# A change to a kernel

A Trainium2 kernel in raw Bass. Each change is traced through the code before it is run; then its result is given, and at the end why.

## The inputs

From the reference program:

~~~python
D_MODEL = 1024
BATCH = 1
SEQ = 128
DEPTH = 2
DEC_BATCH = 1
DEC_SEQ = 512
PAST_LEN = 256
GRID_W = 64
Q_BLOCK = 128
ROPE_THETA = 10000.0
EPS = 1e-6
N_MOD = 6
HEAD_DIM = 64
MIX_W = D_MODEL
MLA_HEADS = 6
MLA_NOPE = 32
MLA_ROPE = 32
MLA_V = 64
KV_RANK = 128
GQA_HEADS = 6
GQA_KV_HEADS = 2
GQA_GROUP = GQA_HEADS // GQA_KV_HEADS
DIFF_HEADS = 4
DIFF_QK = 32
DIFF_V = 64
MLA_W = MLA_HEADS * MLA_V
GQA_W = GQA_HEADS * HEAD_DIM
DIFF_W = DIFF_HEADS * DIFF_V
IN_SIZES = (MLA_HEADS * (MLA_NOPE + MLA_ROPE), KV_RANK, MLA_ROPE,
            GQA_HEADS * HEAD_DIM, GQA_KV_HEADS * HEAD_DIM, GQA_KV_HEADS * HEAD_DIM,
            DIFF_HEADS * 2 * DIFF_QK, DIFF_HEADS * 2 * DIFF_QK, DIFF_HEADS * DIFF_V)
IN_COLS = sum(IN_SIZES)
N_GROUPS = 4
EXPERTS_PER_GROUP = 4
N_EXPERTS = N_GROUPS * EXPERTS_PER_GROUP
TOP_K = 2
D_FF_EXPERT = 256
kernel_name = 'hybrid_diffusion_prefix_trunk_step'
~~~

The reference program's inputs, by name, type and shape:

~~~text
x_prompt: float32 [1, 128, 1024]
x_sample: float32 [1, 512, 1024]
c: float32 [1, 1024]
cache_mla_ckv: float32 [1, 2, 256, 128]
cache_mla_krope: float32 [1, 2, 256, 32]
cache_gqa_k: float32 [1, 2, 256, 2, 64]
cache_gqa_v: float32 [1, 2, 256, 2, 64]
cache_diff_k: float32 [1, 2, 256, 4, 2, 32]
cache_diff_v: float32 [1, 2, 256, 4, 64]
c_ctx: float32 [1024]
norm1_g: float32 [2, 1024]
norm2_g: float32 [2, 1024]
w_mod: float32 [2, 1024, 6144]
b_mod: float32 [2, 6144]
w_in: float32 [2, 1024, 1952]
mla_kv_norm_g: float32 [2, 128]
mla_w_uk: float32 [2, 128, 6, 32]
mla_w_uv: float32 [2, 128, 6, 64]
gqa_q_norm_g: float32 [2, 64]
gqa_k_norm_g: float32 [2, 64]
diff_lambda: float32 [2, 4, 32]
diff_norm_g: float32 [2, 64]
w_out: float32 [2, 1024, 1024]
moe_w_group: float32 [2, 1024, 4]
moe_b_group: float32 [2, 4]
moe_w_router: float32 [2, 1024, 16]
moe_b_router: float32 [2, 16]
moe_w_gate: float32 [2, 16, 1024, 256]
moe_w_up: float32 [2, 16, 1024, 256]
moe_w_down: float32 [2, 16, 256, 1024]
final_norm_g: float32 [1024]
~~~

## The kernel

This version passes the check below. Parts that the changes do not touch are left out, as marked.

~~~python
from contextlib import ExitStack, nullcontext
import numpy as np
import concourse.bass as bass
from concourse import mybir
F32 = mybir.dt.float32
I32 = mybir.dt.int32
BF16 = mybir.dt.bfloat16
ALU = mybir.AluOpType
ACT = mybir.ActivationFunctionType
AX = mybir.AxisListType
P = 128
D = 1024
KC = D // P
DEPTH = 2
T_CTX, T_LAT, PAST = 128, 512, 256
NT = (T_CTX + T_LAT) // P
# ... lines 17 to 22 left out
NE, NGRP, EPG = 16, 4, 4
# ... lines 24 to 26 left out
N_ET = ((N_PAIR + NE * HALF) // HALF - 1 + 1) // 2
# ... lines 28 to 33 stand in the diff
PACK = ((("k_tok", 2 * 640), ("wuk", 3 * P), ("wuv", 384)),
        (("n1col", KC), ("b1col", 2 * KC), ("kv_g", RANK), ("qn_g", 64), ("kn_g", 64)),
        (("df_col", 1), ("lam_in", 128), ("lconst", 8), ("w_rt", KC * 20), ("n2col", KC), ("b_rt", 20)))
NU = 2 + NT
KCOL = [0, 128, 768, 256, 384, 512, 640]
SEEN = [0, 1, 3, 4, 5, 6]
KEYS = NU * P
# ... lines 41 to 58 left out
RING = 4
N_MOD = 12
# ... lines 61 to 69 left out
LATE = (2, 3, 0, 1)
# ... lines 71 to 74 left out
def step_tables():
    at = [LATE[x % RING] for x in range(NE)] + [0]
# ... lines 77 to 100 left out
USE_CUM = [16 * sum({"moe": 0, "out": 4}.get(v[0], 1) for v in USES[:g + 1] if v[3] == u[3])
           for g, u in enumerate(USES)]
def trunk(nc, a, o):
    def scratch(name, shape, dt=F32):
# ... lines 105 to 110 stand in the diff
        def sb(name, cols, dt=F32):
            return ctx.enter_context(nc.sbuf_tensor(name, [P, cols], dt))
        def sem(name):
            return ctx.enter_context(nc.semaphore(name))
        x = sb("x", NT * D)
        hT_region = sb("hT_region", KC * NT * P)
        ring = sb("ring", RING * 4096)
        arena = sb("arena", 6 * KEYS + NU * 768 + NT * D)
        qT = sb("qT", 2 * D)
        work = sb("work", 3072)
        pack = sb("pack", sum(n for group in PACK for _, n in group))
        part, at = {}, 0
# ... lines 123 to 125 left out
        k_tok, wuk, wuv = part["k_tok"], part["wuk"], part["wuv"]
        n1col, b1col, kv_g, qn_g, kn_g = (part[k] for k in ("n1col", "b1col", "kv_g", "qn_g", "kn_g"))
        df_col, lam_in, lconst, w_rt, n2col, b_rt = (
            part[k] for k in ("df_col", "lam_in", "lconst", "w_rt", "n2col", "b_rt"))
        ckvT = sb("ckvT", P)
        ident = sb("ident", P)
        ones = sb("ones", P)
        tri = sb("tri", P, BF16)
# ... lines 134 to 139 stand in the diff
        silu_c = sb("silu_c", KC * 2)
        modrow = sb("modrow", 2 * 512)
        modcol = sb("modcol", 2 * 2 * KC)
# ... lines 143 to 148 left out
        desc = sb("desc", 4)
# ... lines 150 to 152 left out
        lane = sb("lane", P)
# ... lines 154 to 161 left out
        ps = ctx.enter_context(nc.psum_tensor("ps", [P, 8, 512], F32))
# ... lines 163 to 175 left out
        q_tok = [arena[:, Q0 + t * D:Q0 + (t + 1) * D] for t in range(NT)]
        gate1c, gate1l = arena[:, 1024:2048], arena[:, 0:1024]
        b2b = arena[:, 2048:4096].rearrange("p (k n) -> p k n", k=2)
# ... lines 179 to 181 left out
        last_scaled = q_tok[4]
# ... lines 183 to 192 left out
        pr = [[ring[:, 3 * 4096 + 768 * (2 * s + k):3 * 4096 + 768 * (2 * s + k + 1)] for k in range(2)]
              for s in range(2)] + [[ring[:, 4 * 4096 - 1024:4 * 4096 - 256], q_tok[0][:, 0:768]]]
# ... lines 195 to 200 stand in the diff
        h2 = work[:, 1024:2048]
        rt_part = work[:, 2432:2560]
# ... lines 203 to 213 stand in the diff
        cols2T = ps[:, 1, 384:416]
        sum2 = ps[:, 1, 416:456]
        xo_tmp = work[:, 2048:2432]
        logits = work[:, 2944:3044].rearrange("p (t n) -> p t n", t=NT)
# ... lines 218 to 224 left out
        lam4 = small[:, 86:90]
        lam = small[:, 90:91]
        neglam = small[:, 91:92]
        ss2, rs2 = small[:, 104:109], small[:, 109:114]
        ssf, rsf = small[:, 114:119], small[:, 119:124]
        fac, negh = small[:, 39:55], small[:, 55:71]
# ... lines 231 to 271 left out
        s_bcast = sem("s_bcast")
# ... lines 273 to 283 left out
        s_hout = sem("s_hout")
# ... lines 285 to 288 left out
        x_final = sem("x_final")
# ... lines 290 to 297 stand in the diff
        ss1_ready = sem("ss1_ready")
# ... lines 299 to 321 left out
        pt_evac = [sem(f"pt_evac{b}") for b in range(3)]
        pv_done = sem("pv_done")
        o_evac = sem("o_evac")
        sq_ready = sem("sq_ready")
# ... lines 326 to 335 stand in the diff
        rs2_ready = sem("rs2_ready")
        h2_ready = sem("h2_ready")
# ... lines 338 to 343 left out
        lg_ready = sem("lg_ready")
        r_sub = sem("r_sub")
        r_exp = sem("r_exp")
        r_mask = sem("r_mask")
# ... lines 348 to 372 left out
        def units_before(l, t, u, b):
            return l * (NUT if b == 0 else NUT - N_U) + (t * N_U + u if b == 0 else max(t - 1, 0) * N_U + (u if t else 0))
# ... lines 375 to 407 left out
        def rt(n, base=arena):
            v = base[:, RT[0]:RT[0] + n]
            RT[0] += n
            return v
        def v3(v, n):
            return v.rearrange("p (t n) -> p t n", n=n)
# ... lines 414 to 423 stand in the diff
        r_lane, r_tile = rt(2 * NT).bitcast(I32), rt(2 * NT).bitcast(I32)
        r_sl, r_row, r_ex = rt(2 * NT), rt(N_ET), rt(1)
# ... lines 426 to 432 stand in the diff
        pair_ids = hT_region[:, 2560:2560 + 2 * NT * N_ET].bitcast(BF16).rearrange("p (k j i) -> p k j i", j=2, i=N_ET)
        weight_parts = arena[:, 2048:2048 + 3 * NT * N_ET].bitcast(BF16).rearrange("p (k j i) -> p k j i", j=3, i=N_ET)
        place_hot = hT_region[:, 3072:3072 + NT * P].bitcast(BF16).rearrange("p (k n) -> p k n", n=P)
        def small_load(eng, l, k):
            at = sum(n for group in PACK[:k] for _, n in group)
# ... lines 438 to 440 left out
        def _(sp):
            for k, src in enumerate((a["c_ctx"], a["c"][0])):
                sp.dma_start(cond[:, k * KC:(k + 1) * KC], src.rearrange("(p c) -> p c", c=KC)).then_inc(s_cond, 16)
# ... lines 444 to 474 left out
            def down_of(l, e):
                if e >= RING:
                    sp.wait_ge(dn_done[l], steps_of(l, e - RING))
                at = DN0 + 2048 * LATE[e % RING]
# ... lines 479 to 490 left out
            def first_experts(l):
                if l + 1 < DEPTH:
                    at = (l + 1) * N_MOD
# ... lines 494 to 567 left out
        def _(pool):
            dma = pool.dma_start
# ... lines 570 to 636 left out
            for l in range(DEPTH):
                for k in range(2):
                    dma(mod_rows[l, k], a["b_mod"][l]).then_inc(s_once, 16)
            for l in range(DEPTH):
# ... lines 641 to 648 left out
                def squares(t):
# ... lines 650 to 652 left out
                    pool.tensor_tensor(sq.rearrange("p (c n) -> p c n", c=2), oT[:, 6:8, t * P:(t + 1) * P],
                                       oT[:, 6:8, t * P:(t + 1) * P], ALU.mult).then_inc(sq_ready, 1)
                def factors(t):
# ... lines 656 to 659 left out
                    rsqrt(msv[:], msv[:], 4).then_inc(eps_in, 1)
# ... lines 661 to 666 stand in the diff
                    pool.wait_ge(s_rowout[k], 128 * (l + 1))
                def rows(dst, j, landed):
                    for k in range(2):
                        dma(dst[:, k, :], row_b(mod_rows[l, k, j * D:(j + 1) * D], D)).then_inc(landed, 16)
                for t in range(NT - 1):
                    if t == 2:
                        pool.wait_ge(qt_done, l * 2 * NT + 8)
                        for k in range(2):
                            dma(col2rows[2 * KC * k:2 * KC * (k + 1), :],
                                mod_rows[l, k, 3 * D:5 * D].rearrange("(r p) -> r p", p=P)).then_inc(s_col2, 16)
                        rows(a2b, 4, s_a2)
# ... lines 678 to 683 stand in the diff
                pool.wait_ge(s_ctxout, l * 96 + 96)
# ... lines 685 to 690 stand in the diff
                dma(gate2c, row_b(mod_rows[l, 0, 5 * D:6 * D], D)).then_inc(s_gate2, 16)
                def h2_store(t):
                    pool.wait_ge(h2_ready, l * NT + t + 1)
                    dma(h_rows[(1 + t) * P:(2 + t) * P, :], h2).then_inc(s_hout, 16)
                def x_store(t):
# ... lines 696 to 701 stand in the diff
                    if t == NT - 1:
                        rsqrt(rs2[:, t:t + 1], ss2[:, t:t + 1], 1, ss2b).then_inc(rs2_ready, 1)
# ... lines 704 to 713 stand in the diff
                    with if_used(pool, i):
# ... lines 715 to 723 left out
                for i in range(N_ET):
# ... lines 725 to 737 left out
                    if i == 1:
                        if l + 1 < DEPTH:
                            pool.wait_ge(modT_done, 2 * l + 4)
                        dma(gate2l, row_b(mod_rows[l, 1, 5 * D:6 * D], D)).then_inc(s_gate2, 16)
                    if i == 3 and l + 1 == DEPTH:
                        dma(gain_f, row_b(a["final_norm_g"], D)).then_inc(s_once, 16)
# ... lines 744 to 757 left out
            pool.wait_ge(s_ctxout, DEPTH * 96)
# ... lines 759 to 765 stand in the diff
                    act.wait_ge(s_rowout[1 if j < MOD_FIRST else 0], 128 * l)
                for h, rows_ in enumerate(mod_quarters(j)):
                    last = act.activation(rows_, ps[32 * h:32 * h + 2, mod_bank(j), mod_cols(j)], ACT.Copy)
# ... lines 769 to 780 left out
            def key_copies_a(l, u):
# ... lines 782 to 784 left out
                act.activation(kT[:, 3:6, KCOL[u]:KCOL[u] + P],
                               ps[:, 4, 128:512].rearrange("p (j n) -> p j n", j=3),
                               ACT.Copy).then_inc(kA_evac, 1)
# ... lines 788 to 809 left out
            for l in range(DEPTH):
                def hT_copy(t):
                    act.wait_ge(hT_done, l * 2 * NT + 2 * t + 2)
                    act.wait_ge(a1_ready, l + 1)
                    for q in range(4):
                        c = 4 + q
                        k = min(t, 1)
                        last = act.activation(hT[:, c, t * P:(t + 1) * P], ps[:, hT_bank(t, 1), q * P:(q + 1) * P],
                                              ACT.Identity, bias=mod_c[:, 0, k, c:c + 1],
                                              scale=mod_c[:, 1, k, c:c + 1])
                    last.then_inc(hT_evac, 1)
                def z_copies(t):
                    act.wait_ge(z_used_d, l * 4 * NT + 4 * t + 1)
                    act.activation(q_tok[t][:, 0:384].rearrange("p (h n) -> p h n", h=HM)[:, :, 0:32],
                                   ps[:, 0, 0:384].rearrange("p (h n) -> p h n", h=HM)[:, :, 0:32],
                                   ACT.Copy).then_inc(z_used_a, 1)
                    act.wait_ge(z_used_d, l * 4 * NT + 4 * t + 3)
                    act.activation(V[:, 2 + t, 384:512], ps[:, 2, 128:256], ACT.Copy).then_inc(z_used_a, 1)
                def z_copy_last(t):
                    act.wait_ge(z_used_d, l * 4 * NT + 4 * t + 4)
                    act.activation(V[:, 2 + t, 512:768], ps[:, 3, 256:512], ACT.Copy).then_inc(z_used_a, 1)
# ... lines 831 to 842 left out
                    z_copy_last(t)
# ... lines 844 to 851 stand in the diff
# ... lines 852 to 860 left out
                def probsT(k, b):
# ... lines 862 to 864 left out
                    act.wait_ge(pt_done[b], units_before(l, t, u, b) + 1)
                    if t * N_U + u >= 2:
                        act.wait_ge(pv_done, l * NUT + t * N_U + u - 1)
                    if t == 0:
                        act.activation(to.rearrange("p (a n) -> p a n", a=2)[:, :, 0:P],
                                       ps[:, 4, 0:2 * P].rearrange("p (a n) -> p a n", a=2),
                                       ACT.Copy).then_inc(pt_evac[0], 1)
# ... lines 872 to 907 left out
                def x2T_copy(t):
# ... lines 909 to 911 left out
                    act.activation(x2T[:, 4:8, :], ps[:, 7, :].rearrange("p (c n) -> p c n", c=4),
                                   ACT.Copy).then_inc(x2T_evac_a, 1)
                def part_copy(t):
# ... lines 915 to 917 left out
                    act.activation(rt_part, ps[:, 6, 0:P], ACT.Copy).then_inc(rp_evac, 1)
# ... lines 919 to 923 left out
                act.activation(x2T[:, 3:6, :], ps[:, 5, 0:384].rearrange("p (c n) -> p c n", c=3),
# ... lines 925 to 937 stand in the diff
                        if i >= 2:
                            act.wait_ge(gu_done[l], i - 1)
                        act.activation(hgT[i % 2][:, 4:8, :], ps[:, 1, :].rearrange("p (c n) -> p c n", c=4),
                                       ACT.Copy).then_inc(gt_evac_a[l], 1)
# ... lines 942 to 975 left out
# ... lines 976 to 987 stand in the diff
                dve.wait_ge(rs1_ready, DEPTH * NT + t + 1)
                stt(x_t[t], x_t[t], rsf[:, t:t + 1], gain_f, ALU.mult, ALU.mult).then_inc(f_out, 1)
            for l in range(DEPTH):
# ... lines 991 to 1000 left out
                def norm_x(t):
                    dve.wait_ge(rs1_ready, l * NT + t + 1)
                    ts(xn[t % 2], x_t[t], rs1[:, t:t + 1], None, ALU.mult).then_inc(xn_ready, 1)
# ... lines 1004 to 1010 left out
                def rotate(t, src, H, w, outs):
# ... lines 1012 to 1015 left out
                    S = rope_s[:, 0:n].rearrange("p (h k w) -> p h k w", h=H, k=2)
                    s4 = src.rearrange("p h (k w) -> p h k w", k=2)
                    tt(C, s4, cos.unsqueeze(1).unsqueeze(1).to_broadcast([P, H, 2, w]), ALU.mult)
                    first = tt(S, s4, sin.unsqueeze(1).unsqueeze(1).to_broadcast([P, H, 2, w]), ALU.mult)
# ... lines 1020 to 1108 left out
                lp = lam_in[:].rearrange("p (a k n) -> p a k n", a=2, k=2)
# ... lines 1110 to 1117 stand in the diff
                ts(neglam, lam, lconst[:, 0:1], -1.0, ALU.add, ALU.mult)
                dve.drain()
                def query_copy(t):
                    dve.wait_ge(qt_done, l * 2 * NT + 2 * t + 1)
                    cp(qT[:, (t % 2) * D:(t % 2) * D + 512], ps[:, 4, :]).then_inc(qt_evac_d, 1)
                def row_max(k, m):
# ... lines 1124 to 1126 left out
                    if t == 0:
                        i_, o_ = ps[:, 2 * m, 0:P], pr[k % 3][m][:, 0:P]
                    else:
                        i_ = ps[:, 2 * m:2 * m + 2, 0:384]
                        o_ = pr[k % 3][m].rearrange("p (a n) -> p a n", a=2)
                    ts(o_, i_, -pair_of(p)[4], None, ALU.mult, ALU.min, accum_out=col).then_inc(m_ready, 1)
# ... lines 1133 to 1143 left out
                def difference(k):
# ... lines 1145 to 1154 left out
                    if p in (6, 8):
                        to = dbuf if t else dctx
                        if p == 8:
                            dve.wait_ge(pt_done[min(t, 1)], units_before(l, t, 6, min(t, 1)) + 1)
                        elif t >= 2:
                            dve.wait_ge(pt_done[1], units_before(l, t - 1, 7, 1) + 1)
# ... lines 1161 to 1163 left out
                    stt(to, p2, coef[:, 1:2], p1, ALU.mult, ALU.add).then_inc(d_ready, 1)
                def mean_squares(t):
# ... lines 1166 to 1187 stand in the diff
                    dve.drain()
                    stt(a2col, col2[:, :, 1, :], 1.0, n2col.unsqueeze(1).to_broadcast([P, 2, KC]), ALU.add, ALU.mult)
                    dve.drain()
                    w = w_rt[:].rearrange("p (c n) -> p c n", c=KC)
                    if l == 0:
# ... lines 1193 to 1198 stand in the diff
                        dve.drain()
                        tt(prod2, w, col2[:, q, 0, :].unsqueeze(1).to_broadcast([P, 20, KC]), ALU.mult)
# ... lines 1201 to 1203 left out
                def mixer_bias():
                    dve.wait_ge(sum2_done, l + 1)
                    tt(b_rt2, sum2.rearrange("p (k n) -> p k n", k=2),
                       b_rt[:].unsqueeze(1).to_broadcast([P, 2, 20]), ALU.add).then_inc(sum2_used, 1)
# ... lines 1208 to 1211 left out
                for k in range(NP + 1):
                    t, p = divmod(k, N_PR)
                    if k < NP:
# ... lines 1215 to 1220 stand in the diff
                            mixer_shifts()
# ... lines 1222 to 1228 left out
                        probsT(k - 2)
# ... lines 1230 to 1235 stand in the diff
                            query_copy(t + 1)
# ... lines 1237 to 1250 left out
                def mixer_in(t):
# ... lines 1252 to 1258 stand in the diff
                    dve.drain()
# ... lines 1260 to 1268 stand in the diff
                        dve.wait_ge(rp_done, l * (NT - 1) + t)
                    cp(x2T[:, 0:4, :], ps[:, 6, :].rearrange("p (c n) -> p c n", c=4)).then_inc(x2T_evac_d, 1)
                def last_copy(n):
                    c0, c1, at = ((0, 3, 4), None, (6, 8, 7))[n]
# ... lines 1273 to 1276 left out
                def logits_in(t):
                    dve.wait_ge(rt_done, l * NT + t + 1)
                    dve.wait_ge(rs2_ready, l * NT + t + 1)
                    stt(logits[:, t, :], rt_sum if t + 1 < NT else ps[:, 6, 0:20], rs2[:, t:t + 1], b_rt2[:, min(t, 1), :], ALU.mult, ALU.add
                        ).then_inc(lg_ready, 1)
                for t in range(NT):
                    if t == 0:
                        mean_squares(NT - 1)
                    x_add(t, 0)
# ... lines 1286 to 1293 stand in the diff
                        scale_last(0, WO_COLS[2][0])
# ... lines 1295 to 1299 left out
                scale_last(*WO_COLS[2])
# ... lines 1301 to 1355 stand in the diff
                dve.wait_ge(r_ranked, l + 1)
                tt(v3(r_add, NE), ps[:, 5, 0:NT * NE].rearrange("p (t e) -> p t e", e=NE),
                   r_lim.unsqueeze(1).to_broadcast([P, NT, NE]), ALU.is_ge)
# ... lines 1359 to 1362 left out
                tt(v3(r_rank, NE), ps[:, 5, 0:NT * NE].rearrange("p (t e) -> p t e", e=NE),
                   r_excl.unsqueeze(1).to_broadcast([P, NT, NE]), ALU.add)
                dve.drain()
                tt(a4, r_par.unsqueeze(1).unsqueeze(3).to_broadcast([P, NT, NE // 2, 2]), a4, ALU.mult)
# ... lines 1367 to 1377 stand in the diff
                tiles = iota_t[:, 0:N_ET].unsqueeze(1).to_broadcast([P, 2 * NT, N_ET])
                cp(slots_i[:], r_sl)
# ... lines 1380 to 1390 left out
                for k in range(2):
                    one = slice(k * NT, (k + 1) * NT)
                    tt(place_hot[:, one, :], r_lane[:, one].unsqueeze(2).to_broadcast([P, NT, P]),
                       lane[:].unsqueeze(1).to_broadcast([P, NT, P]), ALU.is_equal).then_inc(r_hot, 1)
# ... lines 1395 to 1404 left out
                stt(idx[:], r_row, float(P), w_slot[:], ALU.mult, ALU.add).then_inc(idx_ready, 1)
# ... lines 1406 to 1408 left out
                tt(by_n, by_step[steps], ended.unsqueeze(1).to_broadcast([N_ET, N_TAB, 2 * NE]), ALU.mult)
                ts(experts_i[row, EI_DONE:EI_DONE + NE], r_ends[row, :], P.bit_length() - 1, None, ALU.arith_shift_right)
                ts(experts_i[row, EI_USED:EI_USED + 1], r_ends[row, NE - 1:NE], P.bit_length() - 1, None,
# ... lines 1412 to 1420 stand in the diff
                ts(experts_i[row, EI_RING:EI_RING + N_ET], a_, 4096.0, 4096.0 * LATE[0], ALU.mult, ALU.add)
                ts(experts_i[row, EI_ARENA:EI_ARENA + N_ET], a_, 2048.0, DN0 + 2048.0 * LATE[0], ALU.mult, ALU.add)
# ... lines 1423 to 1428 stand in the diff
                dve.reciprocal(rout_w[:, 0:NT], r_den)
# ... lines 1430 to 1503 left out
        def _(pe):
            mm = pe.matmul
            def tr(out, in_):
                return pe.transpose(out, in_, ident[:])
            pe.sem_inc(k2_done, 1)
# ... lines 1509 to 1515 stand in the diff
                pe.wait_ge(w_landed[USES[g][3]], USE_CUM[g])
# ... lines 1517 to 1531 left out
            def mod_T(l):
# ... lines 1533 to 1535 left out
                for j in range(2):
                    if j == 1:
                        pe.wait_ge(modT_done, 2 * l + 1)
                    for c in range(KC):
                        at = 2 * (KC * j + c)
# ... lines 1541 to 1571 left out
            for l in range(DEPTH):
# ... lines 1573 to 1671 left out
                def probsT(k):
# ... lines 1673 to 1680 left out
                    pe.wait_ge(pt_evac[0], units_before(l, t, u, 0))
# ... lines 1682 to 1688 left out
                    for b in range(3):
                        if b >= 1:
                            pe.wait_ge(pt_evac[b], units_before(l, t, u, b))
                        if p == 7 and b < 2 and t + 1 < NT:
                            pe.wait_ge((qt_evac_d, qt_evac_a)[b], l * NT + t + 2)
# ... lines 1694 to 1700 stand in the diff
                        last.then_inc(pt_done[b], 1)
                def values(k):
# ... lines 1703 to 1705 left out
                    pe.wait_ge(pt_evac[0], units_before(l, t, u, 0) + 1)
                    if t >= 1:
                        pe.wait_ge(pt_evac[1], units_before(l, t, u, 1) + 1)
                        pe.wait_ge(pt_evac[2], units_before(l, t, u, 2) + 1)
# ... lines 1710 to 1720 left out
                def square_sums(t):
                    pe.wait_ge(sq_ready, l * NT + t + 1)
                    pe.wait_ge(pt_evac[2], units_before(l, t + 1, 6, 2) if t + 1 < NT else (l + 1) * (NUT - N_U))
                    for c in range(2):
                        last = mm(ps[:, 6, 2 * c:2 * c + 2], sq[:, c * P:(c + 1) * P], sel64[:],
                                  start=True, stop=True)
# ... lines 1727 to 1740 stand in the diff
                pe.wait_ge(z_used_a, (l + 1) * (3 * NT))
# ... lines 1742 to 1744 left out
                for k in range(NP + 3):
# ... lines 1746 to 1756 left out
                    if k < N_PR and mod_of_step(k) is not None:
# ... lines 1758 to 1764 stand in the diff
                            pe.wait_ge(pt_evac[0], units_before(l, t, 6, 0))
                            if t >= 1:
                                pe.wait_ge(pt_evac[1], units_before(l, t, 6, 1))
# ... lines 1768 to 1770 left out
                def out_block(t, b):
# ... lines 1772 to 1778 left out
                    pe.wait_ge(oT_ready, l * NT + t + 1)
# ... lines 1780 to 1813 left out
                def last_T(n):
                    c0, c1, at = ((0, 3, 4), (3, 6, 5), (6, 8, 7))[n]
# ... lines 1816 to 1857 left out
                for t in range(NT):
                    at, one = ps[:, 5, NE * t:NE * (t + 1)], r_Mb[:, NE * t:NE * (t + 1)]
# ... lines 1860 to 2015 left out
def _packs(g):
# ... lines 2017 to 2021 left out
    k_tok = np.zeros((DEPTH, P, 2, 640), np.float32)
# ... lines 2023 to 2056 left out
~~~

## The check

Each version is built for the chip and then run in the instruction-level simulator with its race detector on. The run must end, and the outputs must be finite and agree with the reference within bounds. A version can fail by a data race, a semaphore race, a deadlock, NaN or inf, wrong values, a read of memory that it has not written, or a refusal by the build. The simulator fills memory that was never written with NaN and refuses most reads of bytes that still belong to an earlier tile.

## Change 1, to the kernel above

~~~diff
--- before.py
+++ after.py
@@ -28,6 +28,7 @@
 N_HALF = 2 * N_ET
 N_TAB = 3
 ROUND_HALF = float(2 ** 23 * HALF)
+TINY = 2.0 ** -126
 MIN_ET = -(-N_PAIR // P)
 EI_RING, EI_ARENA, EI_FORM, EI_LAST, EI_DONE = (N_ET * k for k in range(5))
 EI_USED = EI_DONE + NE
@@ -105,6 +106,7 @@
         return nc.dram_tensor(name, shape, dt).ap()
     mod_rows = scratch("mod_rows", (DEPTH, 2, 6 * D))
     h_rows = scratch("h_rows", (P + NT * P, D))
+    fac_rows = scratch("fac_rows", (DEPTH, NT, 16, P))
     x_rows = [scratch(f"x_rows{l}", (P + NT * P, D)) for l in range(DEPTH)]
     ctx = ExitStack()
     with ctx:
@@ -134,6 +136,7 @@
         ones_b = sb("ones_b", P, BF16)
         rope = sb("rope", NT * 96)
         sel64 = sb("sel64", 2)
+        above = sb("above", EPG * EPG)
         fold = sb("fold", 20)
         cond = sb("cond", KC * 2)
         cond_e = sb("cond_e", KC * 2)
@@ -195,6 +198,9 @@
         prT = [work[:, 1536 * s:1536 * (s + 1)] for s in range(2)]
         dbuf = modrow[:, 0:768]
         dctx = ckvT[:]
+        facT = ckvT[0:16, :]
+        def factors_of(t):
+            return pack[:, D:2 * D].rearrange("p (c n) -> p c n", c=KC)
         sq = modrow[:, 768:1024]
         oT = hT
         x2T = work[:, 0:1024].rearrange("p (c n) -> p c n", c=KC)
@@ -203,11 +209,11 @@
         rt_sum = ps[:, 6, 128:148]
         junk2 = qT[:, D:2 * D]
         col2rows = k_tok[0:4 * KC, 256:256 + P]
-        w_rt2 = [v.rearrange("p (c n) -> p c n", c=KC) for v in (k_tok[:, 384:544], k_tok[:, 896:1056])]
-        w_rt32 = [[k_tok[:, at + 20 * c:at + 20 * c + 32] for c in range(KC)] for at in (384, 896)]
+        w_rt2 = [v.rearrange("p (c n) -> p c n", c=KC) for v in (k_tok[:, 384:544], k_tok[:, 616:776])]
+        w_rt32 = [[k_tok[:, at + 20 * c:at + 20 * c + 32] for c in range(KC)] for at in (384, 616)]
         b_rt2 = k_tok[:, 544:584].rearrange("p (k n) -> p k n", k=2)
-        prod2 = k_tok[:, 1056:1216].rearrange("p (n c) -> p n c", c=KC)
-        part2 = k_tok[:, 1216:1256]
+        prod2 = k_tok[:, 776:936].rearrange("p (n c) -> p n c", c=KC)
+        part2 = k_tok[:, 936:976]
         a2col = small[:, 124:140].rearrange("p (k c) -> p k c", k=2)
         ss2b = small[:, 79:80]
         col2 = k_tok[:, 584:616].rearrange("p (k j c) -> p k j c", k=2, j=2)
@@ -290,8 +296,8 @@
         s_once = sem("s_once")
         s_yleft = sem("s_yleft")
         c_const = sem("c_const")
-        c_cond = sem("c_cond")
-        c_e = sem("c_e")
+        small_in = sem("small_in")
+        exp_small = sem("exp_small")
         mod_done = sem("mod_done")
         mod_evac = sem("mod_evac")
         a1_ready = sem("a1_ready")
@@ -326,10 +332,11 @@
         ms_done = sem("ms_done")
         ms_used = sem("ms_used")
         fac_ready = sem("fac_ready")
+        fT_copied = sem("fT_copied")
+        s_fout = sem("s_fout")
+        s_fin = sem("s_fin")
         r_done = sem("r_done")
         oT_ready = sem("oT_ready")
-        lam_s = sem("lam_s")
-        lam_e = sem("lam_e")
         wo_done = sem("wo_done")
         xo_done = sem("xo_done")
         ss2_ready = sem("ss2_ready")
@@ -414,10 +421,11 @@
         def v4(v):
             return v.rearrange("p (t g e) -> p t g e", t=NT, g=NGRP)
         r_gm, r_gs, r_gex, r_gtop = rt(5), rt(20), rt(20), rt(5)
-        r_t1, r_t2, r_t3, r_og = rt(20), rt(20), rt(5), rt(20)
-        r_sel, r_es, r_m1, r_m2, r_o1, r_o2 = rt(80), rt(20), rt(5), rt(5), rt(20), rt(20)
-        r_es2, r_d, r_ex2, r_den = rt(20), rt(5), rt(5), rt(5)
-        r_O1, r_O2 = rt(80), rt(80)
+        r_place, r_first, r_second = rt(100), rt(100), rt(100)
+        r_sel, r_m = rt(160), rt(10)
+        r_d, r_ex2, r_den = rt(5), rt(5), rt(5)
+        r_O = rt(160)
+        r_O1, r_O2 = r_O[:, 0:80], r_O[:, 80:160]
         r_rank, r_big, r_add = rt(80), rt(N_HALF * NE), rt(80)
         r_c, r_nt, r_incl, r_excl = rt(16), rt(16), rt(16), rt(16)
         r_Mb = rt(40).bitcast(BF16)
@@ -426,7 +434,7 @@
         r_ends = rt(NE).bitcast(I32)
         r_w1, r_w2 = rt(2 * NT), rt(2 * NT)
         r_wb = rt(NT).bitcast(BF16)
-        r_par, r_lim, r_steps, r_le = rt(NE // 2).bitcast(I32), rt(NE), rt(N_TAB), rt(NE * NE)
+        r_par, r_lim, r_steps = rt(NE // 2).bitcast(I32), rt(NE), rt(N_TAB)
         assert RT[0] <= 2048
         TAB0 = 352 + 2 * N_ET
         tile_hot = hT_region[:, 2048:2048 + 2 * NT * N_ET].rearrange("p (k i) -> p k i", i=N_ET)
@@ -661,6 +669,17 @@
                     roots[0] += 1
                     pool.wait_ge(eps_in, roots[0])
                     pool.tensor_tensor(fac[:, 12:16], msv[:], rec1[:], ALU.mult).then_inc(fac_ready, 1)
+                def factors_out(t):
+                    pool.wait_ge(fT_copied, l * NT + t + 1)
+                    dma(fac_rows[l, t], facT).then_inc(s_fout, 16)
+                def factors_in(t):
+                    pool.wait_ge(s_fout, 16 * (l * NT + t + 1))
+                    if t >= 1:
+                        pool.wait_ge(oT_ready, l * NT + t)
+                    by_half = fac_rows[l, t].rearrange("(c m) n -> m c n", m=2)
+                    for m in range(2):
+                        dma(factors_of(t)[64 * m:64 * (m + 1)],
+                            by_half[m].unsqueeze(0).to_broadcast([64, KC, P])).then_inc(s_fin, 16)
                 for j in range(MOD_FIRST, N_MOD):
                     mod_store(l, j)
                 for k in range(2):
@@ -678,6 +697,9 @@
                     if t == 3:
                         pool.wait_ge(qt_done, l * 2 * NT + 10)
                         dma(gain_b, row_b(a["norm2_g"][l], D)).then_inc(s_a2, 16)
+                    if t >= 1:
+                        factors_out(t - 1)
+                        factors_in(t - 1)
                     squares(t)
                     factors(t)
                 pool.wait_ge(s_done, (l + 1) * NS)
@@ -685,6 +707,8 @@
                 dma(gate1c, row_b(mod_rows[l, 0, 2 * D:3 * D], D)).then_inc(s_gate1, 16)
                 dma(gate1l, row_b(mod_rows[l, 1, 2 * D:3 * D], D)).then_inc(s_gate1, 16)
                 rows(b2b, 3, s_bcast)
+                factors_out(NT - 2)
+                factors_in(NT - 2)
                 squares(NT - 1)
                 factors(NT - 1)
                 pool.wait_ge(pv_done, (l + 1) * NUT)
@@ -696,6 +720,9 @@
                     pool.wait_ge(xo_done, l * 15 + 3 * t + 3)
                     dma(x_rows[l][(1 + t) * P:(2 + t) * P, :], x_t[t]).then_inc(s_xout, 16)
                 for t in range(NT):
+                    if t == 1:
+                        pool.wait_ge(s_bcast, (l + 1) * 32)
+                        dma(h_rows[NT * P:(NT + 1) * P, :], b2b[:, 1, :]).then_inc(s_hout, 16)
                     if t >= 1:
                         h2_store(t - 1)
                     pool.wait_ge(ss2_ready, l * NT + t + 1)
@@ -704,10 +731,15 @@
                         break
                     rsqrt(rs2[:, t:t + 1], ss2[:, t:t + 1], 1).then_inc(rs2_ready, 1)
                     x_store(t)
+                    if t == 1:
+                        factors_out(NT - 1)
+                    if t == 2:
+                        factors_in(NT - 1)
+                pool.wait_ge(h2_ready, l * NT + NT)
+                dma(h_rows[NT * P:(NT + 1) * P, :], h2, accum_op=ALU.add).then_inc(s_hout, 16)
                 x_store(NT - 1)
-                h2_store(NT - 1)
                 pool.wait_ge(idx_ready, l + 1)
-                pool.wait_ge(s_hout, l * 80 + 80)
+                pool.wait_ge(s_hout, l * 96 + 96)
                 if l == 0:
                     pool.wait_ge(s_once, 128)
                 def y_store(i):
@@ -759,7 +791,7 @@
         @block.scalar
         def _(act):
             act.wait_ge(s_cond, 32)
-            act.activation(cond_e[:], cond[:], ACT.Exp, scale=-1.0).then_inc(c_e, 1)
+            act.activation(cond_e[:], cond[:], ACT.Exp, scale=-1.0).then_inc(exp_small, 1)
             def mod_copy(l, j):
                 act.wait_ge(mod_done, l * N_MOD + j + 1)
                 if l >= 1 and j < 8:
@@ -844,8 +876,8 @@
                 mod_copy(l, MOD_FIRST)
                 key_copies_a(l, NU - 1)
                 key_copies_b(l, NU - 1)
-                act.wait_ge(lam_s, l + 1)
-                act.activation(lam4[:, 2:4], lam4[:, 0:2], ACT.Exp).then_inc(lam_e, 1)
+                act.wait_ge(small_in, l + 2)
+                act.activation(lam4[:, 2:4], lam4[:, 0:2], ACT.Exp).then_inc(exp_small, 1)
                 def query_copy(t):
                     act.wait_ge(qt_done, l * 2 * NT + 2 * t + 2)
                     act.activation(qT[:, (t % 2) * D + 512:(t % 2) * D + 1024], ps[:, 5, :], ACT.Copy
@@ -925,13 +957,16 @@
                                ACT.Copy).then_inc(last_evac_a, 1)
                 last_sums(1, 0, WO_COLS[2][0], ss2b)
                 last_sums(2, *WO_COLS[2], ss2[:, NT - 1:NT]).then_inc(ss2_ready, 1)
+                act.wait_ge(lg_ready, l * NT + NT)
+                act.wait_ge(s_hout, l * 96 + 16 * NT)
+                act.activation(h2, last_scaled, ACT.Copy, scale=rs2[:, NT - 1:NT]).then_inc(h2_ready, 1)
                 act.wait_ge(r_sub, 2 * l + 1)
                 act.activation(r_gex, r_gs, ACT.Exp).then_inc(r_exp, 1)
-                act.wait_ge(r_sub, 2 * l + 2)
-                act.activation(r_ex2, r_d, ACT.Exp).then_inc(r_exp, 1)
                 if l + 1 < DEPTH:
                     for j in range(MOD_FIRST):
                         mod_copy(l + 1, j)
+                act.wait_ge(r_sub, 2 * l + 2)
+                act.activation(r_ex2, r_d, ACT.Exp).then_inc(r_exp, 1)
                 def rows_in(i):
                     with if_used(act, i):
                         act.wait_ge(gt_done[l], i + 1)
@@ -976,12 +1011,12 @@
         def _(dve):
             tt, ts, stt, cp = dve.tensor_tensor, dve.tensor_scalar, dve.scalar_tensor_tensor, dve.tensor_copy
             red = dve.tensor_reduce
-            dve.wait_ge(c_e, 1)
+            dve.wait_ge(exp_small, 1)
             ts(cond_e[:], cond_e[:], 1.0, None, ALU.add)
             dve.drain()
             dve.reciprocal(cond_e[:], cond_e[:])
             dve.drain()
-            tt(silu_c[:], cond[:], cond_e[:], ALU.mult).then_inc(c_cond, 1)
+            tt(silu_c[:], cond[:], cond_e[:], ALU.mult).then_inc(small_in, 1)
             dve.wait_ge(c_const, 1)
             def final_scale(t):
                 dve.wait_ge(s_once, 144)
@@ -1110,8 +1145,8 @@
                 lw = rope_c[:, 0:64].rearrange("p (a n) -> p a n", a=2)
                 tt(lw, lp[:, :, 0, :], lp[:, :, 1, :], ALU.mult)
                 dve.drain()
-                red(lam4[:, 0:2], lw, AX.X, ALU.add).then_inc(lam_s, 1)
-                dve.wait_ge(lam_e, l + 1)
+                red(lam4[:, 0:2], lw, AX.X, ALU.add).then_inc(small_in, 1)
+                dve.wait_ge(exp_small, l + 2)
                 tt(lam, lam4[:, 2:3], lam4[:, 3:4], ALU.subtract)
                 ts(df_col[:], df_col[:], lconst[:, 1:2], None, ALU.mult)
                 dve.drain()
@@ -1166,22 +1201,22 @@
                     s_ = sums[:, MAPS * (t % 2):MAPS * (t % 2 + 1)]
                     dve.wait_ge(fac_ready, l * NT + t)
                     if t >= 1:
-                        dve.wait_ge(r_done, l * 2 * NT + 2 * t)
+                        dve.wait_ge(r_done, l * NT + t)
                     dve.reciprocal(fac[:, 0:12], s_[:, 0:12])
                     dve.reciprocal(rec1[:], s_[:, 12:20].rearrange("p (h k) -> p h k", k=2)[:, :, 0])
                     dve.drain()
                     dve.wait_ge(ms_done, l * NT + t + 1)
                     tt(msv[:], ps[:, 6, 0:4], rec1[:], ALU.mult).then_inc(ms_used, 1)
+                def factors_copy(t):
+                    dve.wait_ge(r_done, l * NT + t + 1)
+                    cp(facT, ps[0:16, 4, 0:P]).then_inc(fT_copied, 1)
                 def normalise(t):
-                    dve.wait_ge(r_done, l * 2 * NT + 2 * t + 1)
-                    o_ = oT[:, 0:4, t * P:(t + 1) * P]
-                    tt(o_, o_, ps[:, 4, :].rearrange("p (c n) -> p c n", c=4), ALU.mult)
-                    dve.wait_ge(r_done, l * 2 * NT + 2 * t + 2)
-                    o_ = oT[:, 4:6, t * P:(t + 1) * P]
-                    tt(o_, o_, ps[:, 5, 0:256].rearrange("p (c n) -> p c n", c=2), ALU.mult)
+                    dve.wait_ge(s_fin, 32 * (l * NT + t + 1))
+                    f = factors_of(t)
+                    o_ = oT[:, 0:6, t * P:(t + 1) * P]
+                    tt(o_, o_, f[:, 0:6, :], ALU.mult)
                     o_ = oT[:, 6:8, t * P:(t + 1) * P]
-                    stt(o_, o_, df_col[:], ps[:, 5, 256:512].rearrange("p (c n) -> p c n", c=2),
-                        ALU.mult, ALU.mult).then_inc(oT_ready, 1)
+                    stt(o_, o_, df_col[:], f[:, 6:8, :], ALU.mult, ALU.mult).then_inc(oT_ready, 1)
                 def mixer_columns():
                     dve.wait_ge(col2_done, l + 1)
                     cp(col2, cols2T.rearrange("p (k j c) -> p k j c", k=2, j=2)).then_inc(col2_used, 1)
@@ -1193,6 +1228,12 @@
                         red(fold[:], ident[:].rearrange("p (g n) -> p n g", g=4)[:, 0:20, :], AX.X, ALU.add)
                     for q in range(2):
                         tt(w_rt2[q], w, a2col[:, q, :].unsqueeze(2).to_broadcast([P, KC, 20]), ALU.mult)
+                def rank_table():
+                    tt(above[:].rearrange("p (i j) -> p i j", i=EPG),
+                       lane[:, 0:EPG].unsqueeze(1).to_broadcast([P, EPG, EPG]),
+                       lane[:, 0:EPG].unsqueeze(2).to_broadcast([P, EPG, EPG]), ALU.is_ge)
+                    dve.drain()
+                    ts(above[:], above[:], TINY, None, ALU.mult)
                 def mixer_shifts():
                     w = w_rt[:].rearrange("p (c n) -> p n c", c=KC)
                     for q in range(2):
@@ -1215,6 +1256,8 @@
                         row_max(k, 0)
                         row_max(k, 1)
                     if t == NT - 1:
+                        if p == 0 and l == 0:
+                            rank_table()
                         if p == 1:
                             mixer_columns()
                         if p == 2:
@@ -1230,6 +1273,8 @@
                     if k >= 1 and (k - 1) % N_PR >= 6:
                         difference(k - 1)
                     if p == 0 and t >= 2:
+                        factors_copy(t - 2)
+                    if p == 5 and t >= 2:
                         normalise(t - 2)
                     if p == 8:
                         if t + 1 < NT:
@@ -1252,7 +1297,7 @@
                     if t == 0:
                         dve.wait_ge(s_bcast, (l + 1) * (16 * 2))
                     else:
-                        dve.wait_ge(s_hout, l * 80 + 16 * t)
+                        dve.wait_ge(s_hout, l * 96 + 16 + 16 * t)
                     dve.wait_ge(rs2_ready, l * NT + t + 1)
                     k = min(t, 1)
                     stt(h2, x_t[t], rs2[:, t:t + 1], a2b[:, k, :], ALU.mult, ALU.mult)
@@ -1260,9 +1305,6 @@
                     tt(h2, h2, b2b[:, k, :], ALU.add).then_inc(h2_ready, 1)
                 def scale_last(c0, c1):
                     tt(last_scaled[:, c0:c1], x_t[NT - 1][:, c0:c1], a2b[:, 1, c0:c1], ALU.mult)
-                def mixer_in_last():
-                    dve.wait_ge(s_hout, l * 80 + 16 * (NT - 1))
-                    stt(h2, last_scaled, rs2[:, NT - 1:NT], b2b[:, 1, :], ALU.mult, ALU.add).then_inc(h2_ready, 1)
                 def x2T_copy(t):
                     dve.wait_ge(x2T_done, l * 2 * (NT - 1) + 2 * t + 1)
                     if t >= 1:
@@ -1286,8 +1328,12 @@
                     if t >= 1:
                         x2T_copy(t - 1)
                         mixer_in(t - 1)
+                    if t == 1:
+                        normalise(NT - 2)
                     x_add(t, 1)
                     if t == 1:
+                        factors_copy(NT - 1)
+                    if t == 3:
                         normalise(NT - 1)
                     if t == NT - 1:
                         last_copy(0)
@@ -1301,55 +1347,37 @@
                 logits_in(NT - 1)
                 dve.drain()
                 G, E = logits[:, :, 0:4], logits[:, :, 4:20]
-                def bc(v, n):
-                    return v.unsqueeze(2).to_broadcast([P, NT, n])
-                def first_of(vals, top, out):
-                    tt(v3(r_t1, 4), vals, bc(top, 4), ALU.is_equal)
-                    dve.drain()
-                    tt(v3(r_t2, 4), v3(r_t1, 4), desc[:].unsqueeze(1).to_broadcast([P, NT, 4]), ALU.mult)
-                    dve.drain()
-                    red(r_t3, v3(r_t2, 4), AX.X, ALU.max)
-                    dve.drain()
-                    tt(v3(out, 4), v3(r_t2, 4), bc(r_t3, 4), ALU.is_equal)
-                    dve.drain()
+                blocks_ = NT * (1 + NGRP)
+                four = logits.rearrange("p t n -> p (t n)").rearrange("p (b n) -> p b n", n=4)
+                beats = r_big[:, 0:blocks_ * 16].rearrange("p (b i j) -> p b i j", i=4, j=4)
+                tt(beats, four.unsqueeze(2).to_broadcast([P, blocks_, 4, 4]),
+                   four.unsqueeze(3).to_broadcast([P, blocks_, 4, 4]), ALU.subtract)
+                dve.drain()
+                tt(beats, beats, above[:].rearrange("p (i j) -> p i j", i=4).unsqueeze(1).to_broadcast([P, blocks_, 4, 4]),
+                   ALU.is_ge)
+                dve.drain()
+                red(v3(r_place, 4), beats, AX.X, ALU.add)
+                dve.drain()
+                ts(r_first, r_place, 0.0, None, ALU.is_equal)
+                ts(r_second, r_place, 1.0, None, ALU.is_equal)
+                dve.drain()
+                first, second = (v.rearrange("p (t b n) -> p t b n", t=NT, n=4) for v in (r_first, r_second))
+                for o_, O_ in ((first, r_O1), (second, r_O2)):
+                    tt(O_.rearrange("p (t e g) -> p t g e", t=NT, e=EPG), o_[:, :, 1:, :],
+                       first[:, :, 0, :].unsqueeze(3).to_broadcast([P, NT, NGRP, EPG]), ALU.mult)
+                dve.drain()
+                tt(r_Mb, r_O1, r_O2, ALU.add).then_inc(r_mask, 1)
                 red(r_gm, G, AX.X, ALU.max)
                 dve.drain()
-                tt(v3(r_gs, 4), G, bc(r_gm, 4), ALU.subtract).then_inc(r_sub, 1)
-                first_of(G, r_gm, r_og)
-                tt(v4(r_sel), E.rearrange("p t (g e) -> p t g e", g=NGRP),
-                   v3(r_og, 4).unsqueeze(3).to_broadcast([P, NT, NGRP, EPG]), ALU.mult)
-                dve.drain()
-                red(v3(r_es, 4), r_sel.rearrange("p (t g e) -> p t e g", t=NT, g=NGRP), AX.X, ALU.add)
-                dve.drain()
-                red(r_m1, v3(r_es, 4), AX.X, ALU.max)
-                dve.drain()
-                first_of(v3(r_es, 4), r_m1, r_o1)
-                stt(r_es2, r_o1, -3.0e38, r_es, ALU.mult, ALU.add)
-                dve.drain()
-                red(r_m2, v3(r_es2, 4), AX.X, ALU.max)
-                dve.drain()
-                tt(r_d, r_m2, r_m1, ALU.subtract).then_inc(r_sub, 1)
-                first_of(v3(r_es2, 4), r_m2, r_o2)
-                for O_, o_ in ((r_O1, r_o1), (r_O2, r_o2)):
-                    tt(O_.rearrange("p (t e g) -> p t g e", t=NT, e=EPG), v3(r_og, 4).unsqueeze(3).to_broadcast([P, NT, NGRP, EPG]),
-                       v3(o_, 4).unsqueeze(2).to_broadcast([P, NT, NGRP, EPG]), ALU.mult)
-                dve.drain()
-                tt(r_Mb, r_O1, r_O2, ALU.add).then_inc(r_mask, 1)
-                tt(r_le.rearrange("p (e s) -> p e s", e=NE), lane[:, 0:NE].unsqueeze(2).to_broadcast([P, NE, NE]),
-                   lane[:, 0:NE].unsqueeze(1).to_broadcast([P, NE, NE]), ALU.is_ge)
-                mixer_in_last()
+                tt(v3(r_gs, 4), G, r_gm.unsqueeze(2).to_broadcast([P, NT, 4]), ALU.subtract).then_inc(r_sub, 1)
                 dve.wait_ge(r_count, l + 1)
                 ts(r_c, ps[:, 6, 128:128 + NE], HALF / 2 - 0.5, ROUND_HALF, ALU.add, ALU.add)
                 dve.drain()
                 ts(r_nt, r_c, ROUND_HALF, float(HALF), ALU.subtract, ALU.max)
                 dve.drain()
-                b5 = r_big[:, 0:NE * NE].rearrange("p (e s) -> p e s", e=NE)
-                tt(b5, r_nt.unsqueeze(1).to_broadcast([P, NE, NE]),
-                   r_le.rearrange("p (e s) -> p e s", e=NE), ALU.mult)
+                dve.tensor_tensor_scan(r_incl, ones[:, 0:NE], r_nt, 0.0, ALU.mult, ALU.add)
                 ts(r_lim[:, 0:NE:2], r_nt[:, 0:NE:2], -float(HALF), None, ALU.add)
                 ts(r_lim[:, 1:NE:2], r_nt[:, 1:NE:2], 0.0, float(HALF), ALU.mult, ALU.add)
-                dve.drain()
-                red(r_incl, b5, AX.X, ALU.add)
                 dve.drain()
                 cp(r_par, r_incl[:, 0:NE:2])
                 tt(r_excl, r_incl, r_nt, ALU.subtract)
@@ -1367,11 +1395,10 @@
                 dve.drain()
                 tt(r_rank, r_rank, r_add, ALU.add)
                 dve.drain()
-                tt(r_O1, r_O1, r_rank, ALU.mult)
-                tt(r_O2, r_O2, r_rank, ALU.mult)
-                dve.drain()
-                red(r_sl[:, 0:NT], v3(r_O1, NE), AX.X, ALU.add)
-                red(r_sl[:, NT:2 * NT], v3(r_O2, NE), AX.X, ALU.add)
+                tt(r_sel.rearrange("p (k n) -> p k n", k=2), r_O.rearrange("p (k n) -> p k n", k=2),
+                   r_rank.unsqueeze(1).to_broadcast([P, 2, NT * NE]), ALU.mult)
+                dve.drain()
+                red(r_sl, v3(r_sel, NE), AX.X, ALU.add)
                 dve.drain()
                 def by_tile(v):
                     return v.unsqueeze(2).to_broadcast([P, 2 * NT, N_ET])
@@ -1412,9 +1439,6 @@
                    ALU.arith_shift_right)
                 dve.drain()
                 red(r_steps[steps, 0:N_TAB], by_n, AX.X, ALU.add).then_inc(r_hot, 1)
-                dve.wait_ge(r_exp, 2 * l + 2)
-                red(r_gtop, v3(r_gex, 4), AX.X, ALU.add)
-                ts(r_den, r_ex2, 1.0, None, ALU.add)
                 dve.wait_ge(r_rows, 2 * l + 2)
                 by_i = ps[row, 6, TAB0:TAB0 + N_TAB * N_ET].rearrange("p (k i) -> p k i", k=N_TAB)
                 a_ = by_i[:, 0, :]
@@ -1423,6 +1447,18 @@
                 ts(experts_i[row, EI_FORM:EI_FORM + N_ET], by_i[:, 1, :], 2.0, None, ALU.add)
                 ts(experts_i[row, EI_LAST:EI_LAST + N_ET], by_i[:, 2, :], 1.0, float(NE), ALU.add, ALU.min
                    ).then_inc(experts_ready, 1)
+                for k, O_ in enumerate((r_O1, r_O2)):
+                    tt(r_sel[:, 80 * k:80 * (k + 1)].rearrange("p (t e g) -> p t g e", t=NT, e=EPG),
+                       E.rearrange("p t (g e) -> p t g e", g=NGRP),
+                       O_.rearrange("p (t e g) -> p t g e", t=NT, e=EPG), ALU.mult)
+                dve.drain()
+                red(r_m, v3(r_sel, NE), AX.X, ALU.add)
+                dve.drain()
+                tt(r_d, r_m[:, NT:2 * NT], r_m[:, 0:NT], ALU.subtract).then_inc(r_sub, 1)
+                dve.wait_ge(r_exp, 2 * l + 1)
+                red(r_gtop, v3(r_gex, 4), AX.X, ALU.add)
+                dve.wait_ge(r_exp, 2 * l + 2)
+                ts(r_den, r_ex2, 1.0, None, ALU.add)
                 dve.drain()
                 tt(r_den, r_den, r_gtop, ALU.mult)
                 dve.drain()
@@ -1509,7 +1545,7 @@
             pe.sem_inc(hT_evac, 1)
             pe.sem_inc(kA_evac, 1)
             pe.sem_inc(kB_evac, 1)
-            pe.wait_ge(c_cond, 1)
+            pe.wait_ge(small_in, 1)
             pe.wait_ge(c_const, 1)
             def mod_chunk(l, j):
                 g = USE_AT["mod", l, j]
@@ -1694,7 +1730,7 @@
                         if p == 7 and b == 2:
                             pe.wait_ge(ms_used, l * NT + t)
                         if p == 9 and b == 0:
-                            pe.wait_ge(oT_ready, l * NT + t)
+                            pe.wait_ge(fT_copied, l * NT + t)
                         for j in range(4 * b, 4 * b + 4):
                             m, c = divmod(j, 6)
                             last = tr(ps[:, 4 + b, (j % 4) * P:(j % 4 + 1) * P], ab[m][:, c * P:(c + 1) * P])
@@ -1727,14 +1763,7 @@
                     last.then_inc(ms_done, 1)
                 def factors_T(t):
                     pe.wait_ge(fac_ready, l * NT + t + 1)
-                    for r in range(2):
-                        for q in range(4):
-                            u = 4 * r + q
-                            for m in range(2):
-                                last = mm(ps[64 * m:64 * (m + 1), 4 + r, q * P:(q + 1) * P],
-                                          fac[:, 2 * u + m:2 * u + m + 1].to_broadcast([P, 64]), ident[:],
-                                          start=True, stop=True)
-                        last.then_inc(r_done, 1)
+                    tr(ps[0:16, 4, 0:P], fac).then_inc(r_done, 1)
                 pe.wait_ge(kA_evac, (l + 1) * NU + 1)
                 pe.wait_ge(kB_evac, (l + 1) * NU + 1)
                 pe.wait_ge(z_used_d, (l + 1) * (4 * NT))
@@ -1758,7 +1787,6 @@
                         mod_chunk(l, mod_of_step(k))
                     if p == 0 and t >= 2:
                         pe.wait_ge(pt_evac[0], units_before(l, t - 1, 7, 0))
-                        pe.wait_ge(pt_evac[1], units_before(l, t - 1, 7, 1))
                         factors_T(t - 2)
                     if p == 8:
                         if t + 1 < NT:
~~~

### Trace

**Step 1. The hunks in order.**
- `TINY`: a constant. `fac_rows`: DRAM, [DEPTH, NT, 16, P]. `above`: 16 columns of SBUF.
- `facT` is `ckvT[0:16]`. `factors_of` is `pack[:, 1024:2048]`.
- `w_rt2[1]`, `w_rt32[1]`, `prod2` and `part2` move inside `k_tok`.
- `c_cond`, `c_e`, `lam_s`, `lam_e` become `small_in`, `exp_small`; `fT_copied`, `s_fout`, `s_fin` are new.
- Routing scratch is laid out anew and `r_le` goes.
- Pool gains `factors_out`, `factors_in`, a b2 store and an accumulating store; `s_hout` counts 96 per layer.
- ACT writes the last `h2`; the second exp follows the mod copies.
- DVE: one `r_done` per tile, `factors_copy`, a later `normalise`, `rank_table`, rank-based routing, a scan, and weights computed after `experts_ready`.
- PE: one transpose into bank 4 replaces sixteen matmuls.

**Step 2. Merged semaphores.** DVE alone increments `small_in`: `silu_c` gives 1, the lambda sums give 2 and 3. PE waits for 1, ACT for `l + 2`. ACT alone increments `exp_small`: 1, then `l + 2`. Every value has one meaning. The net cost is one more semaphore.

**Step 3. Does the broadcast rebuild the old factors?** Formerly chunk u, half m used column `2*u+m`. `tr(ps[0:16, 4, 0:P], fac)` turns [128,16] into [16,128], all F32. `"(c m) n -> m c n"` selects row 2c+m and sends it to partitions 64m to 64m+63. The factors agree, and the destination's partitions are dim 0.

**Step 4. Can `facT` be overwritten while its DMA reads?** `factors_copy(1)` waits `r_done` 2, which needs `fac_ready` 2. Pool reaches `factors(1)` only after `factors_in(0)`, whose first line waits `s_fout` 16. For tile 4, `factors_in(3)` precedes `factors(4)`. The context probabilities in `dctx` were transposed by PE before `factors_T(0)`, at t = 2. That closes these two uses of `ckvT`.

**Step 5. `fac` and bank 4.** DVE rewrites `fac[:, 0:12]` after `r_done >= l*NT+t`, so the preceding transpose has finished. PE's next bank-4 write at p == 9 waits `fT_copied >= l*NT+t`, meaning copies 0 to t-1; `factors_copy(t-1)` runs at (t+1, 0), where the old normalise ran. The removed wait for `pt_evac[1]` guarded bank 5, which `factors_T` no longer writes.

**Step 6. Does `pack[:, 1024:2048]` hold live data?** It covers k_tok 1024:1280, `wuk` and `wuv`. These feed keys and values, formed before the attention loop; the first write into the region is at t = 2, ordered behind PE through `r_done` and `fT_copied`. The moved router views end at `part2`, 976, and the last window of `w_rt32[1]` ends at 616+140+32 = 788, still inside written `prod2`. `df_col` lies past 2048. The next layer's load of group 0 is left out; it also overwrites `b_rt2`, read by `logits_in(NT-1)`, which is after `normalise(4)` on DVE.

**Step 7. `s_fin`.** Both DMAs of a tile add 16 and DVE waits for 32 per tile. `factors_in(t)` waits `oT_ready >= l*NT+t` first, so the old broadcast has been read and its count is full. No partial counts mix, as the Trainium skill's page on DMA warns when transfers share a semaphore.

**Step 8. Does the longer round trip close a cycle?** Middle trip: Pool iteration 3 waits `qt_done` 10 (the query for tile 4), then `fT_copied` 3 from DVE (4,0), then `oT_ready` 2 from DVE (3,5). `normalise(2)` at (4,5) waits for those DMAs, which need nothing later.

In the tail, `normalise(3)` follows `mixer_in(0)`. Pool issued `factors_in(3)` before `squares(4)`, and `oT_ready` 3 came from (4,5). `factors_copy(4)` is at t = 1; Pool sends after `x_store(1)` and fetches after `x_store(2)`; `normalise(4)` comes after `x_add(3, 1)`. Blocks 0 to 2 need no tile-4 factors. PE's order of output blocks and `x2T` is left out, so only the printed edges are acyclic.

**Step 9. `s_hout` and the last row.** The b2 store gives 16, `h2_store(0)` 32, and `mixer_in(1)` waits 32. `mixer_in(3)` waits 64, `h2_store(3)` gives 80, ACT waits 80, and the accumulate gives 96. Each wait equals everything issued by then. The accumulate follows `h2_ready` 5, behind 80, so b2 has landed. The DMA page asks for exactly this wait before an accumulate, and for GpSimd as issuer. The sum is x·a2·rs2 + b2, as before. `last_scaled` and `rs2` are ordered to ACT by `lg_ready`. The waits of later loads into that part of the arena are left out.

**Step 10. Ranks.** `beats[b,i,j]` is v[j]-v[i]. `above[i,j]` is TINY where j >= i, else 0. Itself: 0 >= TINY is false. An earlier equal value beats, a later equal one does not. Places 0 and 1 are the first and second maxima with the old tie rule. 25 blocks of 16 need 400 columns; `r_big` has N_HALF*NE. Patterns have three free dims. `above` is written at t = 4, layer 0, from `lane`, long before use.

**Step 11. Scratch size and scan.** The head of the scratch grows from 460 to 695 columns, +235, while `r_le` frees 256; the assertion still holds. The scan computes 1·state + n, the inclusive sum; a drain precedes its readers. SBUF grows by 64 bytes; the total cannot be formed from the printed lines.

**Step 12. Weights.** `r_O` is no longer overwritten, so `E*O` summed over NE gives the two chosen logits, k-major; r_d is second minus first. `r_gtop` waits for the first exp, `r_den` for the second. `logits` at work 2944:3044 is now read after `idx_ready` and `experts_ready`. ACT's `rows_in` comes after `r_sub` 2l+2, hence after the read. The Pool gather could be earlier, and its destination is left out.

**Step 13. ACT order.** `mod_copy(l+1, j)` now precedes the second exp. A cycle would need PE to wait for the routing weights before those mod chunks; that order is left out. DVE waits `r_exp` 2l+2 only after `experts_ready`, so the counting matmuls are not held by it.

**Step 14. Weighing.** No printed line shows a fault. The riskiest new access is the factor broadcast into `pack[:, 1024:2048]`, closed by `pool.wait_ge(oT_ready, l * NT + t)` and DVE's wait for `s_fin`. What remains includes a race on late-read `logits`, or a cycle through the moved exp, both resting on unseen lines. The forecast is that the version passes.

Verdict before the run: it passes the check (chance of passing: 73 in 100).

### Result

The version passed the check. It also gave the right result on a Trainium2 chip.

## Why change 1 passed

A near version failed with a data race:

~~~text
RaceCondition: Single-core race (core 0)
WRITE(arena) without proper synchronization with prior op WRITE(arena) that updates s_fin to 112, but this WRITE only waited on s_fin >= 96. Both are SDMA packets (numbered per (queue, engine) ring, over the whole run, in the order their producers registered them): prior is packets on SWDGE queue 0 (qPoolDynamic) engines 0,1,2,3,4,5,6,7,8,9,10,11,12,13,14,15 (#57 on engine 0); current is packets on HWDGE queue of SP (qSPDynamicHW) engines 0,1,2,3,4,5,6,7,8,9,10,11,12,13,14,15 (#33 on engine 0): different DMA queues, and nothing but a waited semaphore orders packets across queues. Remedy: wait  [cut]
[cut]
~~~

From that version to this one:

~~~diff
--- before.py
+++ after.py
@@ -201,6 +201,5 @@
         facT = ckvT[0:16, :]
         def factors_of(t):
-            v = q_tok[1] if t < NT - 2 else arena[:, 4096:5120]
-            return v.rearrange("p (c n) -> p c n", c=KC)
+            return pack[:, D:2 * D].rearrange("p (c n) -> p c n", c=KC)
         sq = modrow[:, 768:1024]
         oT = hT
@@ -211,9 +210,9 @@
         junk2 = qT[:, D:2 * D]
         col2rows = k_tok[0:4 * KC, 256:256 + P]
-        w_rt2 = [v.rearrange("p (c n) -> p c n", c=KC) for v in (k_tok[:, 384:544], k_tok[:, 896:1056])]
-        w_rt32 = [[k_tok[:, at + 20 * c:at + 20 * c + 32] for c in range(KC)] for at in (384, 896)]
+        w_rt2 = [v.rearrange("p (c n) -> p c n", c=KC) for v in (k_tok[:, 384:544], k_tok[:, 616:776])]
+        w_rt32 = [[k_tok[:, at + 20 * c:at + 20 * c + 32] for c in range(KC)] for at in (384, 616)]
         b_rt2 = k_tok[:, 544:584].rearrange("p (k n) -> p k n", k=2)
-        prod2 = k_tok[:, 1056:1216].rearrange("p (n c) -> p n c", c=KC)
-        part2 = k_tok[:, 1216:1256]
+        prod2 = k_tok[:, 776:936].rearrange("p (n c) -> p n c", c=KC)
+        part2 = k_tok[:, 936:976]
         a2col = small[:, 124:140].rearrange("p (k c) -> p k c", k=2)
         ss2b = small[:, 79:80]
~~~

The riskiest spot is where the broadcast factors land, because each tile's two Pool DMAs fill a region other queues may reuse. Here `factors_of` gives `pack[:, D:2 * D]`. The layout puts part of `k_tok`, plus `wuk` and `wuv`, there. `w_rt2[1]`, `prod2` and `part2` now end at column 976, below 1024, so live router data is not overwritten.

In the near version tiles 3 and 4 used `arena[:, 4096:5120]`. Each tile adds 32 to `s_fin`, so 96 covers tiles 0 to 2 and 112 is the first of tile 3's two DMAs, in layer 0. An SP write into `arena` carried only 96. The message does not name it. In the passing version no factor DMA targets `arena`, so that pair cannot overlap.

The rule comes from the message: only a waited semaphore orders packets across queues. The skill's DMA page agrees that neither queue nor engine orders two DMAs. Within `pack`, `pool.wait_ge(oT_ready, l * NT + t)` protects the old factors, and `dve.wait_ge(s_fin, 32 * (l * NT + t + 1))` protects the read. The waits of the next layer's `small_load` are left out.

The trace in hindsight. The forecast was right. Steps 6 and 7 decided it: `pack[:, 1024:2048]` is free when first filled, the router views end at 976, and the DVE wait covers both DMAs of a tile. Step 6 leaves the later overwrite by the group 0 load to left-out lines; steps 9, 12 and 13 likewise rest on unseen loads, gather destinations and PE order. The pass settles these for the simulated run: no race on late-read `logits`, no cycle through the moved exp. The trace did not ask which queue writes the destination after the last factor read, the question on which the near version failed, beyond noting that the load's wait is unseen.

To carry over. When a change adds DMA writes to a borrowed region, list the later writers on every queue and check that each is ordered, by its own wait or through other engines' waits, behind the full semaphore count of the last borrowed write, not just an earlier tile's count.
